# A change to a kernel

A Trainium2 kernel in raw Bass. Each change is traced through the code before it is run; then its result is given, and at the end why.

## The inputs

From the reference program:

~~~python
D_MODEL = 1024
BATCH = 1
SEQ = 1024
DEPTH = 1
DEC_BATCH = 1
DEC_SEQ = 64
PAST_LEN = 256
CHUNK = 64
D_ATTN = D_MODEL // 2
SB_HEADS = 8
SB_HEAD_DIM = D_ATTN // SB_HEADS
SB_BLOCK = 128
D_POOL = D_MODEL - D_ATTN
POOL_WINDOWS = (2, 4, 8, 16)
N_POOL_GROUPS = len(POOL_WINDOWS)
POOL_GROUP = D_POOL // N_POOL_GROUPS
POOL_HIST = max(POOL_WINDOWS) - 1
D_IN = 3 * D_ATTN + D_POOL
N_KEYS = 128
N_EXPERTS = N_KEYS * N_KEYS
PEER_HEADS = 8
PEER_TOPK = 16
PEER_KEY_DIM = 256
KEY_HALF = PEER_KEY_DIM // 2
PEER_BLOCK = 256
EPS = 1e-6
kernel_name = 'hybrid_stickbreak_pool_peer_stream_step'
_drawn_inputs = setup_inputs
def setup_inputs(seed: int = 0) -> dict:
    key = jax.random.key(seed)
    ks = jax.random.split(key, 24)
    n = lambda i, shape: jax.random.normal(ks[i], shape, jnp.float32)
    return {
        'x_prompt': n(0, (BATCH, SEQ, D_MODEL)),
        'x_sample': n(1, (DEC_BATCH, DEC_SEQ, D_MODEL)),
        'cache_k': n(2, (DEPTH, DEC_BATCH, PAST_LEN, SB_HEADS, SB_HEAD_DIM)),
        'cache_v': n(3, (DEPTH, DEC_BATCH, PAST_LEN, SB_HEADS, SB_HEAD_DIM)),
        'state_pool': n(4, (DEPTH, DEC_BATCH, POOL_HIST, D_POOL)),
        'c_prompt': n(5, (BATCH, D_MODEL)),
        'c_sample': n(6, (DEC_BATCH, D_MODEL)),
        'w_ada': n(7, (DEPTH, D_MODEL, 6 * D_MODEL)) * (0.5 * D_MODEL ** -0.5),
        'b_ada': n(8, (DEPTH, 6 * D_MODEL)) * 0.01,
        'g_pre1': 1.0 + 0.05 * n(9, (DEPTH, D_MODEL)),
        'g_post1': 1.0 + 0.05 * n(10, (DEPTH, D_MODEL)),
        'g_pre2': 1.0 + 0.05 * n(11, (DEPTH, D_MODEL)),
        'g_post2': 1.0 + 0.05 * n(12, (DEPTH, D_MODEL)),
        'w_in': n(13, (DEPTH, D_MODEL, D_IN)) * D_MODEL ** -0.5,
        'g_out_a': 1.0 + 0.05 * n(14, (DEPTH, D_ATTN)),
        'g_out_b': 1.0 + 0.05 * n(15, (DEPTH, D_POOL)),
        'w_pool': n(16, (DEPTH, N_POOL_GROUPS, POOL_GROUP, POOL_GROUP)) * POOL_GROUP ** -0.5,
        'pool_scale': 1.0 + 0.1 * n(17, (DEPTH, D_POOL)),
        'w_out': n(18, (DEPTH, D_MODEL, D_MODEL)) * D_MODEL ** -0.5,
        'w_query': n(19, (DEPTH, D_MODEL, PEER_HEADS * PEER_KEY_DIM)) * D_MODEL ** -0.5,
        'sub_keys': n(20, (DEPTH, 2, PEER_HEADS, N_KEYS, KEY_HALF)) * KEY_HALF ** -0.5,
        'u_experts': n(21, (DEPTH, N_EXPERTS, D_MODEL)) * D_MODEL ** -0.5,
        'v_experts': n(22, (DEPTH, N_EXPERTS, D_MODEL)) * D_MODEL ** -0.5,
    }
def setup_inputs(seed=0):
    import zlib
    import numpy as np
    out = dict(_drawn_inputs(seed))
    spreads = {}
    factors = {'cache_k': 3.035, 'g_post2': 4.098}
    for name, (base, spread) in spreads.items():
        noise = np.random.default_rng([zlib.crc32(name.encode()), seed]).standard_normal(out[name].shape)
        drawn = base * np.exp(spread * noise) if base else spread * noise
        out[name] = __import__('jax').numpy.asarray(drawn.astype(out[name].dtype))
    for name, factor in factors.items():
        out[name] = (out[name] * factor).astype(out[name].dtype)
    return out
~~~

## The kernel

This version passes the check below. Parts that the changes do not touch are left out, as marked.

~~~python
from contextlib import ExitStack
import concourse.bass as bass
from concourse import mybir
ALU = mybir.AluOpType
ACT = mybir.ActivationFunctionType
F32 = mybir.dt.float32
U32 = mybir.dt.uint32
AX_X = mybir.AxisListType.X
P = 128
D = 1024
SEQ = 1024
DEC = 64
# ... lines 13 to 26 left out
PH = 8
# ... lines 28 to 41 left out
TILES = [(P * t, P) for t in range(NT)] + [(SEQ, DEC)]
# ... lines 43 to 60 left out
def build(nc, A):
    with ExitStack() as outer:
        def sem(name):
            return outer.enter_context(nc.semaphore(name))
        def dram(name, shape):
            return nc.dram_tensor(name, shape, F32).ap()
        def sbuf(stack, name, shape, dt=F32):
            return stack.enter_context(nc.sbuf_tensor(name, shape, dt))
# ... lines 69 to 79 left out
        with ExitStack() as right:
            with ExitStack() as early:
# ... lines 82 to 87 left out
                S["oT"] = right.enter_context(nc.sbuf_tensor("oT", [P, KC, TOK], F32, side="right"))
                projection(nc, A, S)
            S["aux"] = sbuf(late, "aux", [P, 3 * D])
            S["w_out"] = right.enter_context(nc.sbuf_tensor("w_out_sb", [P, KC, D], F32, side="right"))
# ... lines 92 to 102 left out
            S["find"] = Find(nc, S, late)
            output(nc, A, S)
        experts(nc, A, S)
def modulation(nc, A, S):
# ... lines 107 to 113 left out
    NTILE = len(TILES)
    with ExitStack() as st:
# ... lines 116 to 124 left out
        msq = sb("msq1", [P, NTILE])
        rs = sb("rs1", [P, NTILE])
        tmp = sb("tmp1", [P, NTILE])
# ... lines 128 to 165 left out
        def _(act):
# ... lines 167 to 178 left out
            for t, (_, rows) in enumerate(TILES):
# ... lines 180 to 191 left out
                if t + 2 < NTILE:
# ... lines 193 to 195 left out
        def _(dve):
# ... lines 197 to 219 left out
            for c in range(NCH):
                if c + 1 < NTILE:
# ... lines 222 to 225 left out
                if c < NTILE:
# ... lines 227 to 233 left out
        def _(pe):
# ... lines 235 to 247 left out
            for c in range(NCH):
# ... lines 249 to 254 left out
                if c < NTILE:
                    transposes(c)
def newton(own, nc, mean_sq, y, t):
    own.add(nc.vector.scalar_tensor_tensor(out=t, in0=y, scalar=mean_sq, in1=y, op0=ALU.mult, op1=ALU.mult))
# ... lines 259 to 261 left out
def projection(nc, A, S):
# ... lines 263 to 266 left out
    NTILE = len(TILES)
    jobs = [(kind, f, r) for kind in "kqp" for f in range(FA) for r in range(len(RANGES))]
    jobs += [("v", t, None) for t in range(NTILE)]
# ... lines 270 to 739 left out
class Find:
# ... lines 741 to 785 left out
    def scores(self, pe, n, h):
        nc = self.nc
        pe.wait_ge(self.q_ready, n * PH + (h + 1))
        if not (is_sample(n) and h < 2):
            pe.wait_ge(self.s_read, n * PH + (h - 1))
        for side in range(2):
            last = nc.tensor.matmul(self.ps_s[h % 2][:, side * P:(side + 1) * P], self.qTs[:, side, :],
                                    self.keys[:, 2 * h + side, :], start=True, stop=True, skip_group_check=True)
        last.then_inc(self.s_done, 1)
    def take_q(self, act, n, h):
        nc = self.nc
        act.wait_ge(self.q_done, n * PH + (h + 1))
        if not (is_sample(n) and h == 0):
            act.wait_ge(self.s_done, n * PH + h)
        nc.scalar.activation(self.qTs[:, :, :], self.ps_q[:, 0:2 * P].rearrange("p (k t) -> p k t", k=2), ACT.Copy)\
            .then_inc(self.q_ready, 1)
    def exp_gate(self, act, n, h):
        act.wait_ge(self.gate_ask, n * PH + (h + 1))
        self.nc.scalar.activation(self.gexp[:, :], self.gexp[:, :], ACT.Exp).then_inc(self.gate_exp, 1)
    def top16(self, own, passed, chains):
        nc = self.nc
        def step(ops):
            for op in ops[:-1]:
                own.add(op())
            own.link_apart(ops[-1](), passed)
        step([lambda v=v, src=src: nc.vector.max(v[:, 0:8], src) for v, src, _, _ in chains])
        for v, src, rep, index in chains:
            own.add(nc.vector.max_index(index[:, 0:8], v[:, 0:8], src))
            own.add(nc.vector.match_replace(rep, v[:, 0:8], src, LOWEST))
        own.pass_apart(passed)
        step([lambda v=v, rep=rep: nc.vector.max(v[:, 8:16], rep) for v, _, rep, _ in chains])
        step([lambda v=v, rep=rep, index=index: nc.vector.max_index(index[:, 8:16], v[:, 8:16], rep)
              for v, _, rep, index in chains])
    def search(self, own, dve, passed, n, h):
        nc = self.nc
        s = self.ps_s[h % 2]
        dve.wait_ge(self.s_done, n * PH + (h + 1))
        dve.sem_inc(passed, 1)
        self.top16(own, passed, [(self.v16[:, side, :], s[:, side * P:(side + 1) * P], self.srep[:, side, :],
                                  self.i16[:, side, :]) for side in range(2)])
        dve.sem_inc(self.s_read, 1)
        own.add(nc.vector.tensor_copy(self.i16f[:, :, :], self.i16[:, :, :]))
        own.link_apart(nc.vector.tensor_tensor(self.cand[:, :, :], self.v16[:, 0, :, None].broadcast_to([P, TOPK, TOPK]),
                                               self.v16[:, 1, None, :].broadcast_to([P, TOPK, TOPK]), ALU.add),
                       passed)
        flat = self.cand[:, :, :].rearrange("p a b -> p (a b)")
        self.top16(own, passed, [(self.best[:, :], flat, self.crep[:, :, :].rearrange("p a b -> p (a b)"),
                                  self.sel[:, :])])
        nc.vector.tensor_scalar(self.gexp[:, :], self.best[:, :], self.best[:, 0:1], None, ALU.subtract)\
            .then_inc(self.gate_ask, 1)
        own.add(nc.vector.tensor_scalar(self.selij[:, 0, :], self.sel[:, :], 4, None, ALU.logical_shift_right))
        own.link(nc.vector.tensor_scalar(self.selij[:, 1, :], self.sel[:, :], TOPK - 1, None, ALU.bitwise_and))
        own.link(nc.vector.tensor_copy(self.selijf[:, :, :], self.selij[:, :, :]))
        own.link(nc.vector.tensor_tensor(
            self.onehot[:, :, :], self.selijf[:, :, :].rearrange("p s k -> p (s k)")[:, :, None]
            .broadcast_to([P, 2 * TOPK, TOPK]),
            self.iota[:, None, :].broadcast_to([P, 2 * TOPK, TOPK]), ALU.is_equal))
        for side in range(2):
            at = self.onehot[:, side * TOPK:(side + 1) * TOPK, :]
            own.add(nc.vector.tensor_tensor(at, at, self.i16f[:, side, None, :].broadcast_to([P, TOPK, TOPK]),
                                            ALU.mult))
        own.wait()
        own.link(nc.vector.tensor_reduce(self.picked[:, :, :].rearrange("p s k -> p (s k)"), self.onehot[:, :, :],
                                         AX_X, ALU.add))
        own.link(nc.vector.scalar_tensor_tensor(out=self.idxf[:, :], in0=self.picked[:, 0, :], scalar=float(NKEY),
                                                in1=self.picked[:, 1, :], op0=ALU.mult, op1=ALU.add))
        if is_sample(n):
            for half in range(2):
                p, c = slice(DEC * half, DEC * (half + 1)), slice(width(0) * h, width(0) * (h + 1))
                nc.vector.tensor_copy(self.idx0[p, c], self.idxf[p, :].rearrange("p (k s) -> p k s", s=2)[:, :, half])\
                    .then_inc(self.idx_ready, 1)
        else:
            if not isinstance(n, int) or n > 1:
                dve.wait_ge(self.v_used, slots(n - 1, 0) + TOPK * (h + 1))
            nc.vector.tensor_copy(self.idx[:, TOPK * h:TOPK * (h + 1)], self.idxf[:, :]).then_inc(self.idx_ready, 1)
        dve.wait_ge(self.gate_exp, n * PH + (h + 1))
        own.link(nc.vector.tensor_reduce(self.gsum[:, :], self.gexp[:, :], AX_X, ALU.add))
        own.link(nc.vector.reciprocal(self.gsum[:, :], self.gsum[:, :]))
        if is_sample(n):
            for half in range(2):
                p, c = slice(DEC * half, DEC * (half + 1)), slice(width(0) * h, width(0) * (h + 1))
                own.add(nc.vector.tensor_scalar(
                    self.gate0[p, c], self.gexp[p, :].rearrange("p (k s) -> p k s", s=2)[:, :, half], self.gsum[p, 0:1],
                    None, ALU.mult))
            own.wait()
        else:
            own.link(nc.vector.tensor_scalar(self.gate[:, TOPK * h:TOPK * (h + 1)], self.gexp[:, :], self.gsum[:, 0:1],
                                             None, ALU.mult))
def output(nc, A, S):
    sem = S["sem"]
    const = S["const"]
    eps, ident = const[:, C_EPS:C_EPS + 1], const[:, C_ID:C_ID + P]
    oT, w_out, g1, a2, b2, find = (S[n] for n in ("oT", "w_out", "g1", "a2", "b2", "find"))
    tiles = TILES[-1:] + TILES[:-1]
# ... lines 880 to 886 stand in the diff
        ot = [sb(f"ot{i}", [P, D]) for i in range(2)]
        junk = sb("junk3", [P, D])
        h2 = [sb(f"h2o{i}", [P, D]) for i in range(2)]
        sq = sb("sq3", [P, KC, P])
        msq = sb("msq3", [P, NTILE, 4])
        rs = sb("rs3", [P, NTILE, 4])
        tmp = sb("tmp3", [P, 2])
        ones = sb("ones3", [P, 1])
        ps_a = [st.enter_context(nc.psum_tensor(f"ps_a{i}", [P, 512], F32)) for i in range(2)]
        ps_b = [st.enter_context(nc.psum_tensor(f"ps_b{i}", [P, 512], F32)) for i in range(2)]
        ps_n = st.enter_context(nc.psum_tensor("ps_n", [P, 512], F32))
        ps_tq = st.enter_context(nc.psum_tensor("ps_tq", [P, 512], F32))
        find.banks(ps_tq, ps_tq, [st.enter_context(nc.psum_tensor(f"ps_s3{i}", [P, 512], F32)) for i in range(2)])
        x_full = [sem(f"xo_full{i}") for i in range(NX)]
        ones_set, sq_done, n_done, ab_done, part_done, ab_read = (
            sem(n) for n in ("ones_set", "sq_done3", "n_done", "ab_done", "part_done", "ab_read"))
        ab_root, ab_rs, o_root, x1_root, act_own, dve_own, dve_passed = (
            sem(n) for n in ("ab_root", "ab_rs", "o_root", "x1_root", "act_own3", "dve_own3", "dve_passed3"))
        o_scaled, x1_done, x1_scaled, h2_done = (sem(n) for n in ("o_scaled", "x1_done", "x1_scaled", "h2_done"))
        x1_out = [sem(f"x1_out{i}") for i in range(NX)]
        h2_out = [sem(f"h2_out{i}") for i in range(2)]
        block = st.enter_context(nc.Block())
        def load(eng, t):
            t0, rows = tiles[t]
            src = A["x_p"][t0:t0 + rows, :] if t else A["x_s"][:, :]
            eng.dma_start(xt[t % NX][0:rows, :], src).then_inc(x_full[t % NX], 16)
        @block.sync
        def _(sp):
            for t in range(NX):
                load(sp, t)
            w_v = A["w_query"].rearrange("(k p) n -> p k n", p=P)
            for k in range(KC):
                sp.dma_start(S["w_q"][:, k, :], w_v[:, k, :]).then_inc(S["w_q_full"], 16)
            sp.dma_start(S["keys"][:, :, :], A["keysT"][:, :, :]).then_inc(S["w_q_full"], 16)
            for t, (t0, rows) in enumerate(tiles):
                sp.wait_ge(h2_done, t + 1)
                sp.dma_start(S["x1_d"][t0:t0 + rows, :], xt[t % NX][0:rows, :]).then_inc(x1_out[t % NX], 16)
                sp.dma_start(S["h2_d"][t0:t0 + rows, :], h2[t % 2][0:rows, :]).then_inc(h2_out[t % 2], 16)
                if t + NX < NTILE:
                    sp.wait_ge(x1_out[t % NX], 16 * (t // NX + 1))
                    load(sp, t + NX)
            for b in range(NX):
                sp.wait_ge(x1_out[b], 16 * (NTILE // NX))
            sp.wait_ge(h2_out[0], 16 * 5)
            sp.wait_ge(h2_out[1], 16 * 4)
        @block.scalar
        def _(act):
            act.preload_act_table_set(LOG_EXP)
            own = Chain(act, act_own)
            def squares(t):
                t0, rows = tiles[t]
                if t:
                    act.wait_ge(n_done, t)
                nc.scalar.activation(sq[:, :, 0:rows], oT[:, :, t0:t0 + rows], ACT.Square).then_inc(sq_done, 1)
            def roots(rows, t, cols, src, n, done):
                own.link(nc.scalar.activation(rs[0:rows, t, cols], src, ACT.Ln, scale=1.0 / n, bias=eps[0:rows, :]))
                nc.scalar.activation(rs[0:rows, t, cols], rs[0:rows, t, cols], ACT.Exp, scale=-0.5).then_inc(done, 1)
            def branch_roots(t):
                rows = tiles[t][1]
                act.wait_ge(n_done, t + 1)
                roots(rows, t, slice(0, 2), ps_n[0:rows, 2 * t:2 * t + 2], DA, ab_root)
            def row_root(rows, t, col, src, done):
                cols = slice(col, col + 1)
                own.link(nc.scalar.activation(junk[0:rows, :], src, ACT.Square, accum_out=msq[0:rows, t, cols]))
                roots(rows, t, cols, msq[0:rows, t, cols], D, done)
            squares(0)
            branch_roots(0)
            squares(1)
            def scaled_branch(t):
                rows = tiles[t][1]
                act.wait_ge(ab_rs, t + 1)
                if t >= 2:
                    act.wait_ge(x1_done, t - 1)
                for half in range(2):
                    j = 2 * t + half
                    act.wait_ge(ab_done, j + 1)
                    nc.scalar.activation(ot[t % 2][0:rows, 512 * half:512 * (half + 1)], ps_a[j % 2][0:rows, :],
                                         ACT.Copy, scale=rs[0:rows, t, 0:1]).then_inc(part_done, 1)
                act.wait_ge(ab_read, 2 * (t + 1))
                row_root(rows, t, 2, ot[t % 2][0:rows, :], o_root)
            def residual_root(t):
                act.wait_ge(x1_done, t + 1)
                row_root(tiles[t][1], t, 3, xt[t % NX][0:tiles[t][1], :], x1_root)
            for t in range(NTILE - 1):
                scaled_branch(t)
                if t != 1:
                    residual_root(max(t - 1, 0))
                for h in heads.get(t, [])[1:]:
                    find.take_q(act, 0, h)
                if t == 1:
                    for half in range(2):
                        act.wait_ge(find.h2_tr, half + 1)
                        nc.scalar.activation(
                            find.h2T[:, 4 * half:4 * half + 4, :].rearrange("p k (r t) -> p k r t", r=2),
                            ps_tq[:, :].rearrange("p (k t) -> p k t", k=4)[:, :, None, 0:DEC]
                            .broadcast_to([P, 4, 2, DEC]), ACT.Copy).then_inc(find.h2T_done, 1)
                branch_roots(t + 1)
                for h in heads.get(t + 1, [])[:1]:
                    find.take_q(act, 0, h)
                if t + 2 < NTILE:
                    squares(t + 2)
# ... lines 988 to 995 stand in the diff
        def _(dve):
            own = Chain(dve, dve_own)
            nc.vector.memset(ones[:, :], 1.0).then_inc(ones_set, 1)
            def branch_norms(t):
                rows = tiles[t][1]
                r, y = msq[0:rows, t, 0:2], rs[0:rows, t, 0:2]
                x = tmp[0:rows, 0:2]
                dve.wait_ge(ab_root, t + 1)
                own.add(nc.vector.tensor_scalar(r, ps_n[0:rows, 2 * t:2 * t + 2], 1.0 / DA, EPS, ALU.mult, ALU.add))
                own.link(nc.vector.tensor_tensor(x, y, y, ALU.mult))
                own.link(nc.vector.tensor_tensor(x, x, r, ALU.mult))
                own.link(nc.vector.tensor_scalar(x, x, -0.5, 1.5, ALU.mult, ALU.add))
                nc.vector.tensor_tensor(y, y, x, ALU.mult).then_inc(ab_rs, 1)
                dve.wait_ge(ab_rs, t + 1)
            def norm(rows, t, col):
                cols = slice(col, col + 1)
                r = msq[0:rows, t, cols]
                own.link(nc.vector.tensor_scalar(r, r, 1.0 / D, EPS, ALU.mult, ALU.add))
                newton(own, nc, r, rs[0:rows, t, cols], tmp[0:rows, 0:1])
            def product(t):
                rows = tiles[t][1]
                for half in range(2):
                    j = 2 * t + half
                    c = slice(512 * half, 512 * (half + 1))
                    dve.wait_ge(part_done, j + 1)
                    nc.vector.scalar_tensor_tensor(out=ot[t % 2][0:rows, c], in0=ps_b[j % 2][0:rows, :],
                                                   scalar=rs[0:rows, t, 1:2], in1=ot[t % 2][0:rows, c],
                                                   op0=ALU.mult, op1=ALU.add).then_inc(ab_read, 1)
            def residual(t):
                rows = tiles[t][1]
                dve.wait_ge(o_root, t + 1)
                norm(rows, t, 2)
                o = ot[t % 2][0:rows, :]
                nc.vector.scalar_tensor_tensor(out=o, in0=o, scalar=rs[0:rows, t, 2:3],
                                               in1=g1[seq(t)][0:rows, :], op0=ALU.mult, op1=ALU.mult)\
                    .then_inc(o_scaled, 1)
            def second(t):
                rows = tiles[t][1]
                dve.wait_ge(x1_root, t + 1)
                norm(rows, t, 3)
                if t >= 2:
                    dve.wait_ge(h2_out[t % 2], 16 * (t // 2))
                    dve.wait_ge(find.h2_tr, 2)
                nc.vector.scalar_tensor_tensor(out=h2[t % 2][0:rows, :], in0=xt[t % NX][0:rows, :],
                                               scalar=rs[0:rows, t, 3:4], in1=a2[seq(t)][0:rows, :],
                                               op0=ALU.mult, op1=ALU.mult).then_inc(x1_scaled, 1)
            dve.wait_ge(S["prepared"], KC + 6)
            branch_norms(0)
            for t in range(NTILE - 1):
                product(t)
                if t != 1:
                    residual(max(t - 1, 0))
                if t == 0 or t >= 3:
                    second(max(t - 2, 0))
                branch_norms(t + 1)
                for h in heads.get(t, []):
# ... lines 1052 to 1059 stand in the diff
            second(NTILE - 1)
        @block.gpsimd
        def _(pool):
            def residual(t):
                x, rows = xt[t % NX], tiles[t][1]
                pool.wait_ge(x_full[t % NX], 16 * (t // NX + 1))
                pool.wait_ge(o_scaled, t + 1)
                nc.gpsimd.tensor_tensor(x[0:rows, :], x[0:rows, :], ot[t % 2][0:rows, :], ALU.add).then_inc(x1_done, 1)
            def second(t):
                h, rows = h2[t % 2], tiles[t][1]
                pool.wait_ge(x1_scaled, t + 1)
                nc.gpsimd.tensor_tensor(h[0:rows, :], h[0:rows, :], b2[seq(t)][0:rows, :], ALU.add).then_inc(h2_done, 1)
            residual(0)
            second(0)
            for t in range(1, NTILE - 1):
                residual(t)
                if t >= 2:
                    second(t - 1)
            second(NTILE - 2)
            residual(NTILE - 1)
            second(NTILE - 1)
        @block.tensor
        def _(pe):
            pe.wait_ge(S["prepared"], KC + 6)
            pe.wait_ge(ones_set, 1)
            for t, (t0, rows) in enumerate(tiles):
                if t == 2:
                    pe.wait_ge(h2_done, 1)
                    for half in range(2):
                        if half:
                            pe.wait_ge(find.h2T_done, 1)
                        for q in range(4):
                            k = 4 * half + q
                            last = nc.tensor.transpose(ps_tq[:, q * P:q * P + DEC], h2[0][0:DEC, k * P:(k + 1) * P],
                                                       ident[0:DEC, 0:DEC])
                        last.then_inc(find.h2_tr, 1)
                    pe.wait_ge(find.h2T_done, 2)
# ... lines 1097 to 1102 stand in the diff
                for m in range(2):
                    for f in range(FA):
                        last = nc.tensor.matmul(ps_n[0:rows, 2 * t + m:2 * t + m + 1], sq[:, FA * m + f, 0:rows],
                                                ones[:, :], start=(f == 0), stop=(f == FA - 1), skip_group_check=True)
                last.then_inc(n_done, 1)
                for half in range(2):
                    j = 2 * t + half
                    if j >= 2:
                        pe.wait_ge(ab_read, j - 1)
                    for m, bank in enumerate((ps_a[j % 2], ps_b[j % 2])):
                        for f in range(FA):
                            last = nc.tensor.matmul(bank[0:rows, :], oT[:, FA * m + f, t0:t0 + rows],
# ... lines 1115 to 1121 stand in the diff
                    find.queries(pe, 0, h)
                    find.scores(pe, 0, h)
def experts(nc, A, S):
    sem = S["sem"]
    const = S["const"]
    ident = const[:, C_ID:C_ID + P]
    fold, eps = const[:, C_FOLD:C_FOLD + DEC], const[:, C_EPS:C_EPS + 1]
    find = S["find"]
    h2T, idx, idx0, gate, gate0 = find.h2T, find.idx, find.idx0, find.gate, find.gate0
    h2_tr, h2T_done, q_done, idx_ready, v_used = find.h2_tr, find.h2T_done, find.q_done, find.idx_ready, find.v_used
    with ExitStack() as st:
        sb = lambda n, s, d=F32: st.enter_context(nc.sbuf_tensor(n, s, d))
        ps = lambda n, w=512: st.enter_context(nc.psum_tensor(n, [P, w], F32))
        urow = [sb(f"urow{i}", [P, D]) for i in range(RING)]
        vrow = [sb(f"vrow{i}", [P, D]) for i in range(RING)]
        diag = [sb(f"diag{i}", [P, P]) for i in range(DIAGS)]
        h2n = sb("h2n", [P, D])
        x1 = sb("x1e", [P, D])
        ysum = sb("ysum", [P, D])
        y = sb("ye", [P, D])
        gpost = sb("gpost4", [P, D])
        g2 = [sb(f"g2_{i}", [P, D]) for i in range(2)]
        dots = [sb(f"dots{i}", [P, TOPK]) for i in range(2)]
        gelu = [sb(f"gelu{i}", [P, TOPK]) for i in range(2)]
        wgt = [sb(f"wgt{i}", [P, TOPK]) for i in range(2)]
        msq = sb("msq4", [P, 1])
        rs = sb("rs4", [P, 1])
        tmp = sb("tmp4", [P, 1])
        ps_y = st.enter_context(nc.psum_tensor("ps_y", [P, D], F32))
        ps_h = st.enter_context(nc.psum_tensor("ps_h", [P, D], F32))
        ps_t = ps("ps_tr4")
        find.banks(ps_t, ps("ps_q"), [ps(f"ps_s4{i}") for i in range(2)])
        u_full = [sem(f"u_full{i}") for i in range(RING)]
        v_full = [sem(f"v_full{i}") for i in range(RING)]
        (u_used, h2_in, x1_in, g2_in, h2_copied, dots_done, gelu_done, w_ready, diag_ready, y_root, y_free, y_done,
         y_out) = (sem(n) for n in (
             "u_used", "h2_in", "x1_in", "g2_in", "h2_copied", "dots_done", "gelu_done", "w_ready", "diag_ready",
             "y_root", "y_free", "y_done", "y_out"))
        act_own, dve_own = sem("act_own4"), sem("dve_own4")
        pool_passed, dve_passed = sem("pool_passed"), sem("dve_passed")
        block = st.enter_context(nc.Block())
        def filled(n, h, k):
            s = width(n) * h + k
            if is_sample(n):
                return 16 * (s // RING + 1)
            return n * (16 * SLOTS // RING) + 16 * (s // RING + 1 - SLOTS // 2 // RING)
        def run(eng, start, body, end):
            start()
            body(0, True)
            body(1, True)
            with eng.Fori(0, NT - 2) as i:
                body(i + 2, True)
            body(NT, False)
            end()
        @block.sync
        def _(sp):
            def start():
                for half in range(2):
                    sp.dma_start(h2n[DEC * half:DEC * (half + 1), :], S["h2_d"][SEQ:TOK, :]).then_inc(h2_in, 16)
                for i in range(2):
                    sp.dma_start(g2[i][:, :], S["mod_d"][i:i + 1, 5 * D:6 * D].broadcast_to([P, D]))\
                        .then_inc(g2_in, 16)
                sp.dma_start(gpost[:, :], A["rows"][2:3, :].broadcast_to([P, D])).then_inc(g2_in, 16)
            def store(n):
                sp.wait_ge(y_done, n + 1)
                if is_sample(n):
                    sp.dma_start(A["y_s"][:, :], y[0:DEC, :]).then_inc(y_out, 16)
                else:
                    sp.dma_start(A["y_p"][bass.ds(n * P - P, P), :], y[:, :]).then_inc(y_out, 16)
            def body(n, more):
                if more:
                    sp.wait_ge(h2_copied, n * 2 + 2)
                    sp.wait_ge(h2_tr, n * 2 + 2)
                    sp.dma_start(h2n[:, :], S["h2_d"][bass.ds(n * P, P), :]).then_inc(h2_in, 16)
                if is_sample(n):
                    sp.dma_start(x1[0:DEC, :], S["x1_d"][SEQ:TOK, :]).then_inc(x1_in, 16)
                else:
                    store(n - 1)
                    sp.dma_start(x1[:, :], S["x1_d"][bass.ds(n * P - P, P), :]).then_inc(x1_in, 16)
            run(sp, start, body, lambda: store(NT))
            sp.wait_ge(y_out, 16 * (NT + 1))
        @block.gpsimd
        def _(pool):
# ... lines 1205 to 1214 left out
            def body(n, more):
                for h in range(PH):
                    un, uh = (n, h + 1) if h < PH - 1 else (n + 1, 0)
                    ahead = h < PH - 1 or more
                    if ahead:
                        pool.wait_ge(idx_ready, known(un, uh))
                    for k in range(TOPK):
                        if ahead and k < width(un):
# ... lines 1223 to 1232 left out
        def _(act):
# ... lines 1234 to 1272 left out
            def body(n, more):
                for h in range(PH):
# ... lines 1275 to 1279 left out
                    for k in range(width(n)):
# ... lines 1281 to 1290 left out
                        if k == 3 and more:
                            find.take_q(act, n + 1, h)
                        if h == 0 and k == 9:
                            norm(n - 1)
                    if h == 0:
                        if not is_sample(n):
                            find.exp_gate(act, n, PH - 1)
                    elif more:
                        find.exp_gate(act, n + 1, h - 1)
# ... lines 1300 to 1306 left out
        def _(dve):
# ... lines 1308 to 1339 left out
            PER = PH * find.PASS + FINISH
# ... lines 1341 to 1347 left out
            def body(n, more):
                own.base, own.n = (AHEAD if is_sample(n) else n * PER + (AHEAD - find.PASS - FINISH)), 0
                for h in range(PH):
# ... lines 1351 to 1353 left out
                    if h == 0:
                        if not is_sample(n):
                            finish(n - 1)
                            find.search(own, dve, dve_passed, n, PH - 1)
                    elif more:
                        find.search(own, dve, dve_passed, n + 1, h - 1)
                    if h < PH - 1 or more:
                        weights(un, uh)
                if more:
                    assert own.n == (PER - find.PASS - FINISH if is_sample(n) else PER), own.n
            run(dve, start, body, lambda: finish(NT))
        @block.tensor
        def _(pe):
# ... lines 1367 to 1385 left out
            def body(n, more):
                for h in range(PH):
                    if more:
                        if h == 0:
                            transposes(n + 1)
                        find.queries(pe, n + 1, h)
                    if h == 0 and not is_sample(n):
                        pe.wait_ge(y_free, n)
                    for k in range(width(n)):
                        add_row(n, h, k)
                        if k == width(n) // 2 - 1 and more:
                            find.scores(pe, n + 1, h)
# ... lines 1398 to 1448 left out
~~~

## The check

Each version is built for the chip and then run in the instruction-level simulator with its race detector on. The run must end, and the outputs must be finite and agree with the reference within bounds. A version can fail by a data race, a semaphore race, a deadlock, NaN or inf, wrong values, a read of memory that it has not written, or a refusal by the build. The simulator fills memory that was never written with NaN and refuses most reads of bytes that still belong to an earlier tile. The race detector takes semaphore waits and drains, with what follows from them, as order. Queue order serves between TensorE's matmuls and transposes, except in the row-tile case below; on another engine it does not order a compute instruction's write after an earlier compute instruction's read, whatever the distance. It also counts as data races, when nothing orders them, two engines on one PSUM bank and 32-partition quadrant, reads included; two matmuls from different row tiles of one tiling mode into one bank and quadrant; and two Pool instructions in which different Q7 cores both read or both write the same 16 partitions, the cores being counted from each operand's start partition. A wait on an engine's compute instruction covers its earlier compute instructions. Most reads of SBUF or PSUM bytes last written under another tensor's name are refused, padding included.

## Change 1, to the kernel above

~~~diff
--- before.py
+++ after.py
@@ -880,7 +880,7 @@
     NTILE = len(tiles)
     NX = 3
     seq = lambda t: 1 if t == 0 else 0
-    heads = {2: [0], 3: [1, 2], 4: [3], 5: [4], 6: [5], 7: [6], 8: [7]}
+    heads = {2: [0, 1], 3: [2, 3], 4: [4], 5: [5], 6: [6], 7: [7]}
     with ExitStack() as st:
         sb = lambda n, s, d=F32: st.enter_context(nc.sbuf_tensor(n, s, d))
         xt = [sb(f"xo{i}", [P, D]) for i in range(NX)]
@@ -988,8 +988,6 @@
                 for h in heads.get(t, []):
                     find.exp_gate(act, 0, h)
             residual_root(NTILE - 2)
-            for h in heads[NTILE - 1]:
-                find.exp_gate(act, 0, h)
             scaled_branch(NTILE - 1)
             residual_root(NTILE - 1)
         @block.vector
@@ -1052,8 +1050,6 @@
                     find.search(own, dve, dve_passed, 0, h)
             residual(NTILE - 2)
             second(NTILE - 3)
-            for h in heads[NTILE - 1]:
-                find.search(own, dve, dve_passed, 0, h)
             second(NTILE - 2)
             product(NTILE - 1)
             residual(NTILE - 1)
@@ -1097,6 +1093,8 @@
                     pe.wait_ge(S["w_q_full"], 16 * (KC + 1))
                 for h in heads.get(t, [])[:1]:
                     find.queries(pe, 0, h)
+                    if h == 0:
+                        find.scores(pe, 0, h)
                 pe.wait_ge(sq_done, t + 1)
                 if t:
                     pe.wait_ge(ab_rs, t)
@@ -1115,7 +1113,7 @@
                                                     w_out[:, FA * m + f, 512 * half:512 * (half + 1)],
                                                     start=(f == 0), stop=(f == FA - 1))
                     last.then_inc(ab_done, 1)
-                    if half == 0:
+                    if half == 0 and t > 2:
                         for h in heads.get(t, [])[:1]:
                             find.scores(pe, 0, h)
                 for h in heads.get(t, [])[1:]:
~~~

### Trace

1. The hunks in order.
 - `heads`: head 1 moves from tile 3 to tile 2, heads 2 and 3 are at tile 3, heads 4 to 7 at tiles 4 to 7. Tile 8 has none. This moves `take_q`, `exp_gate`, `search`, `queries` and `scores`.
 - ACT tail: the `exp_gate` loop over `heads[NTILE - 1]` is removed.
 - DVE tail: the matching `search` loop is removed.
 - PE, before the norm matmuls: `scores(pe, 0, h)` is added when `h == 0`. It reads `qTs` and `keys`, writes `ps_s[0]`, waits on `q_ready` and increments `s_done`.
 - PE, after half 0: `scores` for the first head now runs only for `t > 2`.

2. Hunk 1, sizes. `TILES` holds `NT` tiles and the sample tile. With SEQ 1024 and P 128 that is 8 + 1, so NTILE is 9 and the main ACT and DVE loops run t = 0 to 7. The keys 2 to 7 all lie inside them. Heads 0 to 7 appear once each, in ascending order, so the PH counts per tile n = 0 still total 8.

3. Hunks 2 and 3, the removed loops. Does anything still index `heads[8]`? The printed loops use `heads.get(...)`; `branch_roots(8)` at t = 7 is followed by `heads.get(8, [])[:1]`, which is empty. Head 7 gets `exp_gate` in the ACT loop at t = 7 and `search` in the DVE loop at t = 7. The removed `gate_ask` wait and the removed `search` go together. Closed by the `for h in heads.get(t, [])` lines.

4. Hunk 5, counts. Does head 0 lose or double its scores? At t = 2 the new call issues it and `half == 0 and t > 2` skips it; at t = 3 to 7 the old place issues heads 2, 4, 5, 6, 7. Heads 1 and 3 come from `[1:]` after half 1. Eight calls, each in order, so `s_done` gets 8 increments.

5. Hunk 4, the waits of the added call. PE at t = 2 runs the transposes, then `find.queries(pe, 0, 0)`, then `scores(pe, 0, 0)`, whose first line is `pe.wait_ge(self.q_ready, n * PH + (h + 1))`, that is `q_ready >= 1`. Who raises `q_ready`? `take_q` ends with `.then_inc(self.q_ready, 1)`, on ACT. Can ACT reach `take_q(act, 0, 0)` while PE stands there?

6. ACT order for head 0. The two calls in `output` are `heads.get(t, [])[1:]`, which excludes head 0, and `heads.get(t + 1, [])[:1]`, which yields head 0 at t = 1. In that trip the order is `scaled_branch(1)`, no `residual_root` (t is 1), the two `h2T` copies, `branch_roots(2)`, then `take_q(act, 0, 0)`.
 `branch_roots(2)` opens with `act.wait_ge(n_done, t + 1)`, that is `n_done >= 3`.

7. Who raises `n_done` to 3? PE does, by `last.then_inc(n_done, 1)` after the norm matmuls, once per tile. Tiles 0 and 1 give 2. The third comes from tile 2's norm matmuls, which are issued after `pe.wait_ge(sq_done, t + 1)`, and that line stands after the added `scores`.
 So PE waits for `q_ready` 1, ACT waits for `n_done` 3, and each increment lies behind the other's wait. A semaphore wait on an in-order instruction stream holds what follows it.

8. Could some other path break the cycle? `sq_done` 3 came from `squares(2)` at ACT t = 0, so it does not matter. The `h2T` copies need `h2_tr` 1 and 2, which PE's transposes give before `queries`; that exchange completes. `q_done` is raised by `queries`, whose body is left out, but ACT does not reach its wait on it. No printed line increments `q_ready` outside `take_q`, and the same `Find` instance's `take_q` in `experts` belongs to a later block. In the code before the change, `scores(0)` stood after half 0, behind `n_done` 3, so ACT could pass. The move removed exactly that.

9. Remaining places. For head 1 at t = 2, PE issues `queries` after half 1, and ACT's `take_q(act, 0, 1)` stands in trip 2 before `branch_roots(3)`; `n_done` 4 lies in PE's next trip, after `scores(0, 1)`, so PE waits for ACT without ACT needing PE's next trip. `scaled_branch(2)` needs both halves, which precede it. That pair has no cycle. Head 3 at t = 3 has the same order.

10. Weighing. The one fault is the cycle of steps 5 to 8. It involves only in-order waits with fixed counts, so every schedule meets it in tile 2 of `output`. DVE then stalls too, since `branch_norms(2)` waits for `ab_root` 3. The forecast is a run that never ends, with PE at `q_ready >= 1` and ACT at `n_done >= 3`.

Verdict before the run: it deadlocks (chance of passing: 2 in 100).

### Result

The version deadlocked.

~~~text
DeadlockException: Deadlock detected!
simulate(): machine quiescent with 23 timeline(s) still parked — deadlock:
  core 0 I-4112: parked on SemWait { wait: SyncWait { sync_type: semaphore, id: 192, ant_name: Some("h2_done"), wait_mode: sem_ge_imm, wait_value: Some(2), wait_reg: None }, receive_overhead_ns: 0 }
  core 0 I-4199: parked on SemWait { wait: SyncWait { sync_type: semaphore, id: 178, ant_name: Some("n_done"), wait_mode: sem_ge_imm, wait_value: Some(3), wait_reg: None }, receive_overhead_ns: 8 }
  core 0 I-4462: parked on SemWait { wait: SyncWait { sync_type: semaphore, id: 182, ant_name: Some("ab_root"), wait_mode: sem_ge_imm, wait_value: Some(3), wait_reg: None }, receive_overhead_ns: 7 }
[cut]
~~~

## Trying a fix

Steps 5 to 8 found this cycle: I-4199, on `n_done` 3, is ACT in `branch_roots(2)`, and I-4462, on `ab_root` 3, is DVE in `branch_norms(2)`. A repair that keeps the early scores must raise `q_ready` 1 without tile 2's norm matmuls; taking the query before the roots does that.

~~~diff
--- before.py
+++ after.py
@@ -981,7 +981,7 @@
                             ps_tq[:, :].rearrange("p (k t) -> p k t", k=4)[:, :, None, 0:DEC]
                             .broadcast_to([P, 4, 2, DEC]), ACT.Copy).then_inc(find.h2T_done, 1)
-                branch_roots(t + 1)
                 for h in heads.get(t + 1, [])[:1]:
                     find.take_q(act, 0, h)
+                branch_roots(t + 1)
                 if t + 2 < NTILE:
                     squares(t + 2)
~~~

PE issues head 0's `queries`, ACT takes them and raises `q_ready` to 1, PE passes `scores` and then raises `n_done` to 3. For every first head, `queries` and the preceding head's `scores` stand before that tile's norm matmuls, so the earlier `q_done` and `s_done` waits add no cycle. Counts and space stay the same. The risk is a left-out wait in `queries`, or a fault in the moved heads that the deadlock hid. Chance of passing: 90 in 100.

The patched version passed the check.

The pass confirms that taking the query ahead of `branch_roots(t + 1)` cures the deadlock, in the simulator only, as the patched version was not run on a chip. The early scores stay. The swap was needed for head 0 alone; for heads 2, 4, 5, 6 and 7 it only places the roots behind the query copy, and no run tested that part separately. On PE, `scores` for head 0 could instead stand after `last.then_inc(n_done, 1)`.

## Why change 1 failed

Each engine's program stops at an unmet wait, and the code shows that here each of the two increments lies behind the other engine's wait. Before the change, `scores` for head 0 stood after half 0, behind tile 2's norm matmuls, and that place protected the same order on ACT.

A chip would hang too: the Trainium skill's page on hangs names unsatisfiable semaphore waits as a cause.

The trace in hindsight. Steps 5 to 7 decided it, and they hold. The message confirms the stalls of ACT and DVE that step 10 foretold; PE's wait does not appear in the printed part. Step 9's claim that heads 1 and 3 form no cycle is borne out by the patched version, which leaves their calls of `take_q` and `scores` where change 1 put them. The body of `queries` is not printed, but step 8 did not need it for the cycle, since ACT never reaches the wait on `q_done`.

To carry over. When a change moves a consumer call earlier on one engine, list the waits standing before its producer on the other engine, and check that none needs, directly or through a further engine, an increment that now follows the moved call.
